# A change to a kernel

A Trainium2 kernel in Tile. Each change is traced through the code before it is run; then its result is given, and at the end why.

## The reference

~~~python
import jax, jax.numpy as jnp
from jax import lax
import numpy as np
D_MODEL = 2048
BATCH = 1
SEQ = 256
DEPTH = 2
CTX_LEN = 256
GRID_W = 64
D_MIX = D_MODEL
HEAD_DIM = 128
ATTN_W = D_MIX // 2
N_HEADS = ATTN_W // HEAD_DIM
N_KV_HEADS = 2
GQA_GROUP = N_HEADS // N_KV_HEADS
KV_W = N_KV_HEADS * HEAD_DIM
POOL_W = D_MIX // 4
POOL_WINDOWS = (2, 4, 8, 16)
POOL_GROUPS = len(POOL_WINDOWS)
POOL_GC = POOL_W // POOL_GROUPS
FOURIER_W = D_MIX - ATTN_W - POOL_W
FOURIER_GROUPS = 4
FOURIER_GC = FOURIER_W // FOURIER_GROUPS
OFF_Q = 0
OFF_K = OFF_Q + ATTN_W
OFF_V = OFF_K + KV_W
OFF_POOL = OFF_V + KV_W
OFF_FOURIER = OFF_POOL + POOL_W
OFF_GATE = OFF_FOURIER + FOURIER_W
IN_W = OFF_GATE + D_MIX
Q_BLOCK = 128
ROPE_THETA = 10000.0
AXIS_ROT = HEAD_DIM // 2
EPS = 1e-6
kernel_name = "hybrid_gqa_pool_fourier_prefix_dit"
def rmsnorm(x, g):
    xf = x.astype(jnp.float32)
    y = xf * lax.rsqrt(jnp.mean(xf * xf, axis=-1, keepdims=True) + EPS)
    return (y * g.astype(jnp.float32)).astype(x.dtype)
def axial_rope_tables(n):
    rows_count = n // GRID_W
    row = jnp.broadcast_to(jnp.arange(rows_count, dtype=jnp.float32)[:, None], (rows_count, GRID_W)).reshape(-1)
    col = jnp.broadcast_to(jnp.arange(GRID_W, dtype=jnp.float32)[None, :], (rows_count, GRID_W)).reshape(-1)
    inv = ROPE_THETA ** (-jnp.arange(0, AXIS_ROT, 2, dtype=jnp.float32) / AXIS_ROT)
    ang = jnp.stack([row[:, None] * inv, col[:, None] * inv], axis=1)
    return jnp.cos(ang), jnp.sin(ang)
def apply_axial_rope(x, cos, sin):
    B, N, H, _ = x.shape
    xr = x.astype(jnp.float32).reshape(B, N, H, 2, 2, AXIS_ROT // 2)
    x1, x2 = xr[..., 0, :], xr[..., 1, :]
    c = cos[None, :, None]
    s = sin[None, :, None]
    out = jnp.stack([x1 * c - x2 * s, x2 * c + x1 * s], axis=-2)
    return out.reshape(B, N, H, HEAD_DIM).astype(x.dtype)
def attend(qg, keys, vals):
    s = jnp.einsum('bqkgd,bskd->bkgqs', qg, keys, preferred_element_type=jnp.float32) * (HEAD_DIM ** -0.5)
    p = jax.nn.softmax(s, axis=-1).astype(vals.dtype)
    return jnp.einsum('bkgqs,bskd->bqkgd', p, vals)
def latent_attention(q, k, v, kc, vc):
    B, N = q.shape[:2]
    keys = jnp.concatenate([kc, k], axis=1)
    vals = jnp.concatenate([vc, v], axis=1)
    nb = N // Q_BLOCK
    qb = q.reshape(B, nb, Q_BLOCK, N_KV_HEADS, GQA_GROUP, HEAD_DIM).transpose(1, 0, 2, 3, 4, 5)
    o = lax.map(lambda qi: attend(qi, keys, vals), qb)
    return o.transpose(1, 0, 2, 3, 4, 5).reshape(B, N, ATTN_W)
def context_attention(qc, kc, vc):
    B, C = qc.shape[:2]
    qg = qc.reshape(B, C, N_KV_HEADS, GQA_GROUP, HEAD_DIM)
    return attend(qg, kc, vc).reshape(B, C, ATTN_W)
def multiscale_pool(u, pool_w, pool_scale):
    B, N, _ = u.shape
    uf = u.astype(jnp.float32).reshape(B, N, POOL_GROUPS, POOL_GC)
    cs = jnp.concatenate([jnp.zeros((B, 1, POOL_GROUPS, POOL_GC), jnp.float32), jnp.cumsum(uf, axis=1)], axis=1)
    t = jnp.arange(N, dtype=jnp.int32)
    outs = []
    for gi, win in enumerate(POOL_WINDOWS):
        lo = jnp.clip(t - win // 2, 0, N - 1)
        hi = jnp.clip(t + (win - win // 2) - 1, 0, N - 1)
        cnt = (hi - lo + 1).astype(jnp.float32)
        csg = cs[:, :, gi]
        win_sum = jnp.take(csg, hi + 1, axis=1) - jnp.take(csg, lo, axis=1)
        outs.append(win_sum / cnt[None, :, None] - uf[:, :, gi])
    pooled = jnp.stack(outs, axis=2).astype(u.dtype)
    y = jnp.einsum('bngc,gcd->bngd', pooled, pool_w).reshape(B, N, POOL_W)
    return y * pool_scale
def fourier_mix(u, fourier_w):
    B, N, _ = u.shape
    uf = u.astype(jnp.float32).reshape(B, N, FOURIER_GROUPS, FOURIER_GC)
    f = jnp.fft.fft2(uf, axes=(1, 3), norm='ortho').real.astype(u.dtype)
    return jnp.einsum('bngc,gcd->bngd', f, fourier_w).reshape(B, N, FOURIER_W)
def split_proj(p):
    return (p[..., OFF_Q:OFF_K], p[..., OFF_K:OFF_V], p[..., OFF_V:OFF_POOL],
            p[..., OFF_POOL:OFF_FOURIER], p[..., OFF_FOURIER:OFF_GATE], p[..., OFF_GATE:])
def merge_branches(att, u_pool, u_four, g, pool_w, pool_scale, fourier_w, w_out):
    mixed = jnp.concatenate([att, multiscale_pool(u_pool, pool_w, pool_scale), fourier_mix(u_four, fourier_w)], axis=-1)
    return (mixed * jax.nn.silu(g)) @ w_out
def setup_inputs(seed: int = 0) -> dict:
    key = jax.random.key(seed)
    ks = jax.random.split(key, 20)
    f32 = jnp.float32
    nrm = lambda k, shape: jax.random.normal(k, shape, f32)
    return {
        "x": nrm(ks[0], (BATCH, SEQ, D_MODEL)),
        "c": nrm(ks[1], (BATCH, D_MODEL)),
        "ctx": nrm(ks[2], (BATCH, CTX_LEN, D_MODEL)),
        "c_ctx": nrm(ks[3], (D_MODEL,)),
        "ada_w": nrm(ks[4], (DEPTH, D_MODEL, 3 * D_MODEL)) * (0.5 * D_MODEL ** -0.5),
        "ada_b": nrm(ks[5], (DEPTH, 3 * D_MODEL)) * 0.01,
        "norm_g": 1.0 + 0.02 * nrm(ks[6], (DEPTH, D_MODEL)),
        "w_in": nrm(ks[7], (DEPTH, D_MODEL, IN_W)) * (D_MODEL ** -0.5),
        "q_norm_g": 1.0 + 0.02 * nrm(ks[8], (DEPTH, HEAD_DIM)),
        "k_norm_g": 1.0 + 0.02 * nrm(ks[9], (DEPTH, HEAD_DIM)),
        "pool_w": nrm(ks[10], (DEPTH, POOL_GROUPS, POOL_GC, POOL_GC)) * (POOL_GC ** -0.5),
        "pool_scale": 1.0 + 0.02 * nrm(ks[11], (DEPTH, POOL_W)),
        "fourier_w": nrm(ks[12], (DEPTH, FOURIER_GROUPS, FOURIER_GC, FOURIER_GC)) * (FOURIER_GC ** -0.5),
        "w_out": nrm(ks[13], (DEPTH, D_MIX, D_MODEL)) * (D_MIX ** -0.5),
        "final_norm_g": 1.0 + 0.02 * nrm(ks[14], (D_MODEL,)),
    }
def reference(x, c, ctx, c_ctx, ada_w, ada_b, norm_g, w_in, q_norm_g, k_norm_g,
              pool_w, pool_scale, fourier_w, w_out, final_norm_g):
    B, N, _ = x.shape
    C = ctx.shape[1]
    cos, sin = axial_rope_tables(N)
    xc = ctx
    for l in range(DEPTH):
        last = l == DEPTH - 1
        shift, scale, gate = jnp.split(jax.nn.silu(c) @ ada_w[l] + ada_b[l], 3, axis=-1)
        shift_c, scale_c, gate_c = jnp.split(jax.nn.silu(c_ctx) @ ada_w[l] + ada_b[l], 3, axis=-1)
        h = rmsnorm(x, norm_g[l]) * (1.0 + scale[:, None]) + shift[:, None]
        hc = rmsnorm(xc, norm_g[l]) * (1.0 + scale_c) + shift_c
        if last:
            pkv = hc @ w_in[l][:, OFF_K:OFF_POOL]
            kc, vc = pkv[..., :KV_W], pkv[..., KV_W:]
        else:
            qc, kc, vc, upc, ufc, gc = split_proj(hc @ w_in[l])
        kc = rmsnorm(kc.reshape(B, C, N_KV_HEADS, HEAD_DIM), k_norm_g[l])
        vc = vc.reshape(B, C, N_KV_HEADS, HEAD_DIM)
        q, k, v, up, uf, g = split_proj(h @ w_in[l])
        q = apply_axial_rope(rmsnorm(q.reshape(B, N, N_HEADS, HEAD_DIM), q_norm_g[l]), cos, sin)
        k = apply_axial_rope(rmsnorm(k.reshape(B, N, N_KV_HEADS, HEAD_DIM), k_norm_g[l]), cos, sin)
        v = v.reshape(B, N, N_KV_HEADS, HEAD_DIM)
        att = latent_attention(q, k, v, kc, vc)
        out = merge_branches(att, up, uf, g, pool_w[l], pool_scale[l], fourier_w[l], w_out[l])
        x_new = x + gate[:, None] * out
        if not last:
            qc = rmsnorm(qc.reshape(B, C, N_HEADS, HEAD_DIM), q_norm_g[l])
            attc = context_attention(qc, kc, vc)
            outc = merge_branches(attc, upc, ufc, gc, pool_w[l], pool_scale[l], fourier_w[l], w_out[l])
            xc = xc + gate_c * outc
        x = x_new
    return rmsnorm(x, final_norm_g)
_drawn_inputs = setup_inputs
def setup_inputs(seed=0):
    import zlib
    import numpy as np
    out = dict(_drawn_inputs(seed))
    spreads = {}
    factors = {'ctx': 5.366,
     'ada_b': 8.0,
     'norm_g': 8.0,
     'q_norm_g': 8.0,
     'k_norm_g': 8.0,
     'pool_scale': 8.0,
     'final_norm_g': 2.787}
    for name, (base, spread) in spreads.items():
        noise = np.random.default_rng([zlib.crc32(name.encode()), seed]).standard_normal(out[name].shape)
        drawn = base * np.exp(spread * noise) if base else spread * noise
        out[name] = __import__('jax').numpy.asarray(drawn.astype(out[name].dtype))
    for name, factor in factors.items():
        out[name] = (out[name] * factor).astype(out[name].dtype)
    return out
~~~

## The kernel

This version passes the check below. Lines that stand in the diff are not repeated here, as marked.

~~~python
import math
from contextlib import ExitStack
import numpy as np
import concourse.bacc as bacc
import concourse.bass as bass
import concourse.tile as tile
from concourse import mybir
from concourse._compat import with_exitstack
from concourse.bass_utils import run_bass_kernel_spmd
F32 = mybir.dt.float32
F32R = mybir.dt.float32r
I32 = mybir.dt.int32
BF16 = mybir.dt.bfloat16
AF = mybir.ActivationFunctionType
ALU = mybir.AluOpType
AX = mybir.AxisListType
P = 128
D = 2048
KT = D // P
N = 256
C = 256
T = N + C
# ... lines 23 to 28 stand in the diff
    ctx: ExitStack,
    tc: tile.TileContext,
    xT: bass.AP,
    vec: bass.AP,
    cb: bass.AP,
    ada0: bass.AP,
    adar: bass.AP,
# ... lines 36 to 41 stand in the diff
    rope: bass.AP,
    band: bass.AP,
    icnt: bass.AP,
    dft: bass.AP,
    cc: bass.AP,
    sel: bass.AP,
    ident: bass.AP,
    out: bass.AP,
):
    nc = tc.nc
    V, S, G, PE = nc.vector, nc.scalar, nc.gpsimd, nc.tensor
    const = ctx.enter_context(tc.tile_pool(name="const", bufs=1))
# ... lines 54 to 67 stand in the diff
        return f"{s}_{count[0]}"
    def t2(s, shape=(P, 512), dt=F32):
        return t2p.tile(list(shape), dt, tag="t2", name=name(s))
    def mmt():
        return mm.tile([P, 512], F32, tag="mm", name=name("mm"))
    def smt():
        return sm.tile([P, 512], F32, tag="sm", name=name("sm"))
    vt = const.tile([P, VW], F32, name="vt")
    nc.sync.dma_start(vt, vec)
    xk = []
    for g in range(4):
        a = ap_.tile([P, 4, T], F32, tag=f"A{g}", name=f"x0_{g}")
        nc.sync.dma_start(a, xT[:, 4 * g : 4 * g + 4])
        xk.append(a)
    idt = const.tile([P, P], F32, name="idt")
    nc.sync.dma_start(idt, ident)
    selt = const.tile([P, 2], F32, name="selt")
    nc.sync.dma_start(selt, sel)
    ones = const.tile([P, P], F32, name="ones")
    V.memset(ones, 1.0)
    epst = const.tile([P, 1], F32, name="epst")
    V.memset(epst, EPS)
    acc = const.tile([P, 64, 2, 2], F32, name="acc")
    V.memset(acc, 0.0)
    ab = [const.tile([P, 2, KT, 2], F32, name=f"ab{l}") for l in range(2)]
    gate = [const.tile([P, KT, 2], F32, name=f"gate{l}") for l in range(2)]
    adab = vt[:, VB : VB + 96]
    ng = vt[:, VG : VG + 32]
    fg = vt[:, VF : VF + 16]
    psc = vt[:, VS : VS + 8]
    def silu(dst, src, tmp):
        S.activation(tmp, src, AF.Tanh, scale=0.5)
        V.tensor_scalar(tmp, tmp, 1.0, 0.5, op0=ALU.add, op1=ALU.mult)
        V.tensor_mul(dst, tmp, src)
    def split(src, hi, lo):
        S.copy(hi, src)
        V.tensor_sub(lo, src, hi.bitcast(F32))
    def wpiece(ap, shape):
        raw = wp.tile(list(shape), F32, tag="raw", name=name("raw"))
        nc.sync.dma_start(raw, ap)
        hi = wp.tile(list(shape), F32R, tag="whi", name=name("whi"))
# ... lines 109 to 124 stand in the diff
                t = t2("cbtmp")
                silu(cbt[:, v, 512 * j : 512 * j + 512], cbt[:, v, 512 * j : 512 * j + 512], t)
# ... lines 127 to 140 stand in the diff
    def fill(n=1):
        for _ in range(n):
            if next(ada, None) is not None:
                done[0] += 1
    def fill_to(n):
        while done[0] < n:
            fill()
    def ada_cols(dst, u0, b0):
        n = KT
        V.tensor_add(dst, acc[:, u0 : u0 + n, 0, :], acc[:, u0 : u0 + n, 1, :])
        V.tensor_add(dst, dst, adab[:, b0 : b0 + n].unsqueeze(2).to_broadcast([P, n, 2]))
# ... lines 152 to 159 stand in the diff
    def rsqrt_small(ss, n, final):
        v = sp.tile([P, n], F32, tag="nv", name=name("nv"))
        V.tensor_scalar(v, ss, 1.0 / P, EPS, op0=ALU.mult, op1=ALU.add)
        y = sp.tile([P, n], F32, tag="ny", name=name("ny"))
        t = sp.tile([P, n], F32, tag="nt", name=name("nt"))
        yi, vi = y.bitcast(I32), v.bitcast(I32)
        V.tensor_scalar(yi, vi, 1, None, op0=ALU.logical_shift_right)
        V.tensor_scalar(yi, yi, -1, 0x5F3759DF, op0=ALU.mult, op1=ALU.add)
        for i in range(3):
            f = final if i == 2 else 1.0
            V.scalar_tensor_tensor(t, v, -0.5 * f, y, op0=ALU.mult, op1=ALU.mult)
            V.tensor_mul(t, t, y)
            V.scalar_tensor_tensor(y, t, 1.5 * f, y, op0=ALU.add, op1=ALU.mult)
        return y
    class H:
# ... lines 175 to 187 stand in the diff
            for j in range(2):
                k = 2 * kk + j
                PE.matmul(a, h.hi[k][:, c], hi[:, j], start=(k == 0), stop=False)
                PE.matmul(a, h.hi[k][:, c], lo[:, j], start=False, stop=False)
                PE.matmul(a, h.lo[k][:, c], hi[:, j], start=False, stop=(k == KT - 1))
    def b_chunk(l, ch, h, ntt, nfill):
        accs = [mmt() for _ in range(ntt)]
        for kk in range(8):
            hi, lo = wpiece(wb[l, ch, kk], (P, 2, 512))
            b_piece(h, accs, kk, hi, lo)
            fill(nfill)
        return accs
    def a_tile(w, h, order, nt, nfill):
        a = mmt()
        for half in range(2):
            hi, lo = wpiece(w[half], (P, 8, P))
            for j in range(8):
                k = order[half * 8 + j]
                st, en = half == 0 and j == 0, half == 1 and j == 7
                PE.matmul(a[:, :nt], hi[:, j], h.hi[k][:, :nt], start=st, stop=False)
                PE.matmul(a[:, :nt], hi[:, j], h.lo[k][:, :nt], start=False, stop=False)
                PE.matmul(a[:, :nt], lo[:, j], h.hi[k][:, :nt], start=False, stop=en)
# ... lines 210 to 219 stand in the diff
        nc.sync.dma_start(pwt, pw[l])
# ... lines 221 to 234 stand in the diff
                V.scalar_tensor_tensor(
# ... lines 236 to 265 stand in the diff
        rt = t2("rope", (P, 2, 2, P))
        nc.sync.dma_start(rt, rope)
        gc = const.tile([P, 2, P], F32, tag="gc", name=name("gc"))
        V.tensor_copy(gc, gt[:, 0:4:2])
        tabs = []
        for w in range(2):
            tb = const.tile([P, 2, 2, P], F32, tag=f"tab{w}", name=name("tab"))
            for i in range(2):
                V.tensor_mul(tb[:, i], rt[:, i], gt[:, 2 * w + i].unsqueeze(1).to_broadcast([P, 2, P]))
            tabs.append(tb)
        return gc, tabs
    def norm_rope(raws, nh, col, tabs, w, final):
        ntt = len(raws)
        ss = sp.tile([P, ntt, nh], F32, tag="ss", name=name("ss"))
        for i, (tt, r) in enumerate(raws):
            sq = t2("sq", (P, nh, P))
            S.activation(sq, r[:, col : col + nh * P].rearrange("p (h d) -> p h d", d=P), AF.Square)
            V.tensor_reduce(ss[:, i], sq, axis=AX.X, op=ALU.add)
        y = rsqrt_small(ss.rearrange("p a b -> p (a b)"), ntt * nh, final)
        gc, tb = tabs[0], tabs[1][w]
        for i, (tt, r) in enumerate(raws):
            qn = t2("qn", (P, nh, P))
            V.tensor_mul(
                qn, r[:, col : col + nh * P].rearrange("p (h d) -> p h d", d=P),
                y[:, i * nh : i * nh + nh].unsqueeze(2).to_broadcast([P, nh, P]),
            )
            qo = t2("qo", (P, nh, P))
            if tt >= 2:
                V.tensor_mul(qo, qn, gc[:, w].unsqueeze(1).to_broadcast([P, nh, P]))
            else:
                tm = t2("tm", (P, nh, P))
                V.tensor_mul(qo, qn, tb[:, 0, tt].unsqueeze(1).to_broadcast([P, nh, P]))
                for hf in range(2):
                    shp = dict(a=2, b=2)
                    src = qn.rearrange("p h (a b c) -> p h a b c", **shp)[:, :, :, 1 - hf]
                    dst = tm.rearrange("p h (a b c) -> p h a b c", **shp)[:, :, :, hf]
                    tab = tb[:, 1, tt].rearrange("p (a b c) -> p a b c", **shp)[:, :, hf].unsqueeze(1).to_broadcast([P, nh, 2, 32])
                    V.tensor_mul(dst, src, tab)
                V.tensor_add(qo, qo, tm)
            yield tt, qo
    def evac_raw(accs):
        res = []
        for tt, a in enumerate(accs):
            r = t2("raw")
# ... lines 310 to 323 stand in the diff
                S.activation(p[:, :nk], s[:, :nk], AF.Exp, bias=nm[:, 0:1], accum_out=nm[:, 1:2])
                V.reciprocal(nm[:, 1:2], nm[:, 1:2])
                V.tensor_scalar(p[:, :nk], p[:, :nk], nm[:, 1:2], None, op0=ALU.mult)
                ps.append(p)
            o = smt()
            for i, kt in enumerate(kts):
# ... lines 330 to 339 stand in the diff
        off = 0 if l == 0 else N
        if l == 0:
            mixed = [None] * 4
            for g in range(4):
# ... lines 344 to 384 stand in the diff
        if l == 0:
            xs = [None] * 4
# ... lines 387 to 468 stand in the diff
    band = np.zeros((4, P, 2, N), np.float32)
    icnt = np.zeros((4, P, N), np.float32)
    for gi, win in enumerate(WINDOWS):
        lo = np.clip(t - win // 2, 0, N - 1)
        hi = np.clip(t + (win - win // 2) - 1, 0, N - 1)
        cnt = hi - lo + 1
        m = ((t[:, None] >= lo[None]) & (t[:, None] <= hi[None])).astype(np.float32)
        m[t, t] -= cnt
        band[gi] = m.reshape(2, P, N).transpose(1, 0, 2)
        icnt[gi] = (1.0 / cnt)[None]
    ang = 2 * np.pi * (np.outer(t, t) % N) / N
    d = np.concatenate([np.cos(ang), np.sin(ang)], 1).astype(np.float32)
    dft = d.reshape(2, P, 512).transpose(1, 0, 2)
    e = np.arange(P)
    an = 2 * np.pi * (np.outer(e, e) % P) / P
    cc = np.stack([np.cos(an), -np.sin(an)], 1).astype(np.float32)
    f4 = np.float32
    inv = (f4(10000.0) ** (-np.arange(0, 64, 2, dtype=f4) / f4(64))).astype(f4)
    row = (t // 64).astype(f4)
    col = (t % 64).astype(f4)
    ag = np.stack([row[:, None] * inv, col[:, None] * inv], 1).astype(f8)
    c4 = np.stack([np.cos(ag), np.cos(ag)], 2).reshape(N, P)
# ... lines 491 to 498 stand in the diff
        np.asarray(a) for a in (x, c, ctx, c_ctx, ada_w, ada_b, norm_g, w_in, q_norm_g, k_norm_g, pool_w, pool_scale, fourier_w, w_out, final_norm_g)
    )
    def cols(a):
        return a.reshape(-1, P).T
    t = {}
    t["xT"] = np.concatenate([x[0], ctx[0]], 0).T.reshape(KT, P, T).transpose(1, 0, 2)
    cv = np.stack([c[0], c_ctx], 0)
    t["vec"] = np.concatenate(
        [cols(ada_b), cols(norm_g), cols(final_norm_g), cols(pool_scale), cv.reshape(2, KT, P).transpose(2, 1, 0).reshape(P, 2 * KT)], 1
    )
    t["cb"] = np.broadcast_to(cv[None], (P, 2, D))
    a0 = ada_w[0, :, : 2 * D].reshape(8, 2, P, 2, 8, 256)
    t["ada0"] = a0.transpose(4, 0, 2, 1, 3, 5).reshape(8, 8, P, 2, 512)
    ar = np.concatenate([ada_w[0, :, 2 * D :], ada_w[1]], 1)
    t["adar"] = ar.reshape(2, 1024, 64, P).transpose(2, 0, 3, 1)
# ... lines 514 to 519 stand in the diff
        return g.reshape(2, 2, 2, 32)[:, :, ::-1].reshape(2, P)
    gq = np.stack([q_norm_g, sw(q_norm_g), k_norm_g, sw(k_norm_g)], 1)
    t["gqk"] = np.broadcast_to(gq[:, None], (2, P, 4, P))
    t["pw"] = pool_w.transpose(0, 2, 1, 3)
# ... lines 524 to 530 stand in the diff
    feeds, args = {}, {}
    for n in _NAMES:
        a = arrays[n]
        feeds[f"in_{n}"] = a
        args[n] = nc.dram_tensor(f"in_{n}", a.shape, mybir.dt.from_np(a.dtype), kind="ExternalInput").ap()
    args["out"] = nc.dram_tensor("out_0", (P, KT, N), F32, kind="ExternalOutput").ap()
    with tile.TileContext(nc) as tc:
        backbone(tc, **args)
    r = run_bass_kernel_spmd(nc, [feeds], core_ids=[0])
    y = r.results[0]["out_0"]
    return np.ascontiguousarray(y.transpose(2, 1, 0)).reshape(1, N, D)
~~~

## The check

Each version is built for the chip and then run in the instruction-level simulator with its race detector on. The run must end, and the outputs must be finite and agree with the reference within bounds. A version can fail by a data race, a semaphore race, a deadlock, NaN or inf, wrong values, a read of memory that it has not written, or a refusal by the build. The simulator fills memory that was never written with NaN and refuses most reads of bytes that still belong to an earlier tile. Tile gives a tile its slot at its first write; tiles of one tag take their slots in the order in which the code first writes them, while other ready work may be reordered; a deadlock over slots is found when the kernel is built. The race detector takes semaphore waits and drains, with what follows from them, as order. Queue order serves between TensorE's matmuls and transposes, except in the row-tile case below; on another engine it does not order a compute instruction's write after an earlier compute instruction's read, whatever the distance. It also counts as data races, when nothing orders them, two engines on one PSUM bank and 32-partition quadrant, reads included; two matmuls from different row tiles of one tiling mode into one bank and quadrant; and two Pool instructions in which different Q7 cores both read or both write the same 16 partitions, the cores being counted from each operand's start partition. A wait on an engine's compute instruction covers its earlier compute instructions. Most reads of SBUF or PSUM bytes last written under another tensor's name are refused, padding included.

## Change 1, to the kernel above

~~~diff
--- before.py
+++ after.py
@@ -23,6 +23,7 @@
 NH = 8
 EPS = 1e-6
 WINDOWS = (2, 4, 8, 16)
+LOW = -400
 VB, VG, VF, VS, VC, VW = 0, 96, 128, 144, 152, 184
 @with_exitstack
 def backbone(
@@ -36,6 +37,7 @@
     wb: bass.AP,
     wg: bass.AP,
     wo: bass.AP,
+    wgs: bass.AP,
     gqk: bass.AP,
     pw: bass.AP,
     fw: bass.AP,
@@ -54,14 +56,11 @@
     hp = ctx.enter_context(tc.tile_pool(name="hp", bufs=1))
     ap_ = ctx.enter_context(tc.tile_pool(name="ap", bufs=1))
     wp = ctx.enter_context(tc.tile_pool(name="wp", bufs=3))
-    rp = ctx.enter_context(tc.tile_pool(name="rp", bufs=2))
-    t2p = ctx.enter_context(tc.tile_pool(name="t2p", bufs=8))
-    f4p = ctx.enter_context(tc.tile_pool(name="f4p", bufs=3))
-    q8p = ctx.enter_context(tc.tile_pool(name="q8p", bufs=2))
-    kvp = ctx.enter_context(tc.tile_pool(name="kvp", bufs=1))
+    t2p = ctx.enter_context(tc.tile_pool(name="t2p", bufs=9))
     sp = ctx.enter_context(tc.tile_pool(name="sp", bufs=4))
     mm = ctx.enter_context(tc.tile_pool(name="mm", bufs=4, space=bass.MemoryType.PSUM))
     sm = ctx.enter_context(tc.tile_pool(name="sm", bufs=4, space=bass.MemoryType.PSUM))
+    late = {}
     count = [0]
     def name(s):
         count[0] += 1
@@ -109,16 +108,8 @@
         lo = wp.tile(list(shape), F32R, tag="wlo", name=name("wlo"))
         split(raw, hi, lo)
         return hi, lo
-    cs = q8p.tile([P, KT, P], F32R, tag="q8", name="cs")
-    V.memset(cs.bitcast(F32), 0.0)
-    csil = const.tile([P, 2 * KT], F32, name="csil")
-    ctmp = const.tile([P, 2 * KT], F32, name="ctmp")
-    silu(csil, vt[:, VC : VC + 2 * KT], ctmp)
-    csv = csil.rearrange("p (k v) -> p k v", v=2)
-    S.copy(cs[:, :, 0:2], csv)
-    V.tensor_sub(cs[:, :, 2:4], csv, cs[:, :, 0:2].bitcast(F32))
-    cbt = const.tile([P, 2, D], F32, name="cbt")
     def load_cb():
+        cbt = late["cbt"]
         nc.sync.dma_start(cbt, cb)
         for v in range(2):
             for j in range(4):
@@ -127,14 +118,16 @@
     def ada_units():
         for u in range(64):
             for h in range(2):
-                raw = rp.tile([P, 1024], F32, tag="araw", name=name("araw"))
-                nc.sync.dma_start(raw, adar[u, h])
-                for v in range(2 if u < 48 else 1):
-                    junk = rp.tile([P, 1024], BF16, tag="ajunk", bufs=1, name=name("ajunk"))
-                    V.scalar_tensor_tensor(
-                        junk, raw, 1.0, cbt[:, v, 1024 * h : 1024 * h + 1024],
-                        op0=ALU.mult, op1=ALU.mult, accum_out=acc[:, u, h, v : v + 1],
-                    )
+                rp, cbt = late["rp"], late["cbt"]
+                with tc.high_priority(offset=LOW):
+                    raw = rp.tile([P, 1024], F32, tag="araw", name=name("araw"))
+                    nc.sync.dma_start(raw, adar[u, h])
+                    for v in range(2 if u < 48 else 1):
+                        junk = rp.tile([P, 1024], BF16, tag="ajunk", bufs=1, name=name("ajunk"))
+                        V.scalar_tensor_tensor(
+                            junk, raw, 1.0, cbt[:, v, 1024 * h : 1024 * h + 1024],
+                            op0=ALU.mult, op1=ALU.mult, accum_out=acc[:, u, h, v : v + 1],
+                        )
                 yield u
     ada = ada_units()
     done = [0]
@@ -152,8 +145,7 @@
     def scale_cols(dst, l):
         V.tensor_scalar(dst, dst, 1.0, None, op0=ALU.add)
         V.tensor_mul(dst, dst, ng[:, l * KT : (l + 1) * KT].unsqueeze(2).to_broadcast([P, KT, 2]))
-    def rstd_row(ss, nt):
-        r = t2("rstd", (P, nt))
+    def rstd_row(ss, r):
         S.activation(r, ss, AF.Sqrt, bias=epst, scale=1.0 / D)
         V.reciprocal(r, r)
         return r
@@ -175,13 +167,14 @@
         def __init__(self, nt, tag):
             self.hi = [hp.tile([P, nt], F32R, tag=f"hh{k}", name=name(tag + "h")) for k in range(KT)]
             self.lo = [hp.tile([P, nt], F32R, tag=f"hl{k}", name=name(tag + "l")) for k in range(KT)]
-    def make_h(h, k, x, rstd, l):
+    def make_h(h, k, x, rstd, l, vs=(0, 1)):
         xn = t2("xn", (P, T))
-        V.tensor_mul(xn, x, rstd)
-        for v in range(2):
+        al = slice(vs[0] * N, vs[-1] * N + N)
+        V.tensor_mul(xn[:, al], x[:, al], rstd[:, al])
+        for v in vs:
             c = slice(v * N, v * N + N)
             V.tensor_scalar(xn[:, c], xn[:, c], ab[l][:, 1, k, v : v + 1], ab[l][:, 0, k, v : v + 1], op0=ALU.mult, op1=ALU.add)
-        split(xn, h.hi[k], h.lo[k])
+        split(xn[:, al], h.hi[k][:, al], h.lo[k][:, al])
     def b_piece(h, accs, kk, hi, lo):
         for tt, a in enumerate(accs):
             c = slice(tt * P, tt * P + P)
@@ -210,10 +203,15 @@
             fill(nfill)
         return a
     def evac_tok(accs, ntt, ncol=512):
-        u = q8p.tile([P, 4, 512], F32, tag="q8", name=name("u"))
+        hi = late["q8"].tile([P, 4, 512], F32R, tag="q8", name=name("uh"))
+        lo = late["q8"].tile([P, 4, 512], F32R, tag="q8", name=name("ul"))
         for tt in range(ntt):
-            S.copy(u[:, tt], accs[tt])
-        return u
+            split(accs[tt], hi[:, tt], lo[:, tt])
+        return hi, lo
+    def mm3(o, ah, al, bh, bl, start=True, stop=True):
+        PE.matmul(o, ah, bh, start=start, stop=False)
+        PE.matmul(o, ah, bl, start=False, stop=False)
+        PE.matmul(o, al, bh, start=False, stop=stop)
     def pool_branch(l, u, mixed, off, nst):
         nt = nst * N
         pwt = t2("pw", (P, 4, P))
@@ -221,14 +219,20 @@
         for g in range(4):
             bt = t2("band", (P, 2, N))
             nc.sync.dma_start(bt, band[g])
+            br = t2("bandr", (P, 2, N), F32R)
+            S.copy(br, bt)
             it = t2("icnt", (P, N))
             nc.sync.dma_start(it, icnt[g])
             z = smt()
             for s in range(nst):
                 for mt in range(2):
-                    PE.matmul(z[:, s * N : s * N + N], u[:, 2 * s + mt, g * P : g * P + P], bt[:, mt], start=mt == 0, stop=mt == 1)
+                    for i in range(2):
+                        PE.matmul(
+                            z[:, s * N : s * N + N], u[i][:, 2 * s + mt, g * P : g * P + P], br[:, mt],
+                            start=mt == 0 and i == 0, stop=mt == 1 and i == 1,
+                        )
             zs = t2("z", (P, nt))
-            V.tensor_copy(zs, z[:, :nt])
+            S.copy(zs, z[:, :nt])
             y = smt()
             PE.matmul(y[:, :nt], pwt[:, g], zs, start=True, stop=True)
             for s in range(nst):
@@ -236,30 +240,38 @@
                     mixed[2][:, g, off + s * N : off + s * N + N], y[:, s * N : s * N + N], psc[:, l * 4 + g : l * 4 + g + 1], it,
                     op0=ALU.mult, op1=ALU.mult,
                 )
+    def f4(s, shape):
+        return late["f4"].tile(list(shape), F32R, tag="f4", name=name(s))
     def fourier_branch(l, u, mixed, off, nst):
         nt = nst * N
         fwt = t2("fw", (P, 512))
         nc.sync.dma_start(fwt, fw[l])
         cct = t2("cct", (P, 2, P))
         nc.sync.dma_start(cct, cc)
-        dt_ = f4p.tile([P, 2, 512], F32, tag="f4", name=name("dft"))
-        nc.sync.dma_start(dt_, dft)
-        fab = f4p.tile([P, 2, 4, P], F32, tag="f4", name=name("fab"))
+        dr = wp.tile([P, 2, 512], F32, tag="raw", name=name("dft"))
+        nc.sync.dma_start(dr, dft)
+        dh, dl = f4("dh", (P, 2, 512)), f4("dl", (P, 2, 512))
+        split(dr, dh, dl)
+        fh, fl = f4("fh", (P, 2, 512)), f4("fl", (P, 2, 512))
         for i in range(2):
             f = smt()
             PE.matmul(f, cct[:, i], fwt, start=True, stop=True)
-            S.activation(fab[:, i].rearrange("p g d -> p (g d)"), f, AF.Copy, scale=1.0 / math.sqrt(N * P))
+            fs = 1.0 / math.sqrt(N * P)
+            S.activation(fh[:, i], f, AF.Copy, scale=fs)
+            V.scalar_tensor_tensor(fl[:, i], f, fs, fh[:, i].bitcast(F32), op0=ALU.mult, op1=ALU.subtract)
         for g in range(4):
-            pt = f4p.tile([P, 2, nst, N], F32, tag="f4", name=name("pf"))
+            c = slice(g * P, g * P + P)
+            y = smt()
             for s in range(nst):
                 z = smt()
                 for mt in range(2):
-                    PE.matmul(z, u[:, 2 * s + mt, g * P : g * P + P], dt_[:, mt], start=mt == 0, stop=mt == 1)
-                S.copy(pt[:, :, s], z.rearrange("p (i n) -> p i n", i=2))
-            y = smt()
-            for i in range(2):
-                PE.matmul(y[:, :nt], fab[:, i, g], pt[:, i].rearrange("p s n -> p (s n)"), start=i == 0, stop=i == 1)
-            V.tensor_copy(mixed[3][:, g, off : off + nt], y[:, :nt])
+                    mm3(z, u[0][:, 2 * s + mt, c], u[1][:, 2 * s + mt, c], dh[:, mt], dl[:, mt], mt == 0, mt == 1)
+                zh, zl = t2("zh", (P, 512), F32R), t2("zl", (P, 512), F32R)
+                split(z, zh, zl)
+                for i in range(2):
+                    ci = slice(i * N, i * N + N)
+                    mm3(y[:, s * N : s * N + N], fh[:, i, c], fl[:, i, c], zh[:, ci], zl[:, ci], i == 0, i == 1)
+            S.copy(mixed[3][:, g, off : off + nt], y[:, :nt])
     def rope_tables(l):
         gt = t2("gqk", (P, 4, P))
         nc.sync.dma_start(gt, gqk[l])
@@ -310,14 +322,17 @@
             S.copy(r, a)
             res.append((tt, r))
         return res
-    def attention(g, qT, kT, vt_, mixed, off, ntt):
+    def attention(g, qT, kT, vv, mixed, off, ntt):
         for qt in range(ntt):
             kts = range(4) if qt < 2 else range(2, 4)
             k0, nk = kts[0] * P, len(kts) * P
+            c = slice(qt * P, qt * P + P)
+            ck = slice(k0, k0 + nk)
+            cg = slice(g * P, g * P + P)
             ps = []
             for h in range(4):
                 s = smt()
-                PE.matmul(s[:, :nk], qT[:, h, qt * P : qt * P + P], kT[:, g, k0 : k0 + nk], start=True, stop=True)
+                mm3(s[:, :nk], qT[0][:, h, c], qT[1][:, h, c], kT[0][:, g, ck], kT[1][:, g, ck])
                 nm = sp.tile([P, 2], F32, tag="nm", bufs=8, name=name("nm"))
                 V.tensor_reduce(nm[:, 0:1], s[:, :nk], axis=AX.X, op=ALU.max, negate=True)
                 p = t2("p")
@@ -330,10 +345,10 @@
                 tp = smt()
                 for h in range(4):
                     PE.transpose(tp[:, h * P : h * P + P], ps[h][:, i * P : i * P + P], idt)
-                pt = t2("pt")
-                (S.copy if i % 2 else V.tensor_copy)(pt, tp)
-                PE.matmul(o, vt_[:, kt, g * P : g * P + P], pt, start=i == 0, stop=i == len(kts) - 1)
-            V.tensor_copy(mixed[g][:, :, off + qt * P : off + qt * P + P], o.rearrange("p (h n) -> p h n", h=4))
+                ph, pl = t2("pth", (P, 512), F32R), t2("ptl", (P, 512), F32R)
+                split(tp, ph, pl)
+                mm3(o, vv[0][:, kt, cg], vv[1][:, kt, cg], ph, pl, i == 0, i == len(kts) - 1)
+            S.copy(mixed[g][:, :, off + qt * P : off + qt * P + P], o.rearrange("p (h n) -> p h n", h=4))
     def layer(l, h, xs, chunk0):
         nst = 2 if l == 0 else 1
         nt, ntt = nst * N, 2 * nst
@@ -344,41 +359,48 @@
                 mixed[g] = ap_.tile([P, 4, T], F32, tag=f"A{g}", name=name("mix"))
         else:
             mixed = xs
-        accs = chunk0()
+        accs, early = chunk0()
         tabs = rope_tables(l)
         u = evac_tok(accs, ntt)
+        eg = {m: gate_evac(a, nt) for m, a in early.items()}
         pool_branch(l, u, mixed, off, nst)
+        def gated(m, th):
+            mx = mixed[m // 4][:, m % 4, off : off + nt]
+            V.scalar_tensor_tensor(mx, mx, 0.5, th, op0=ALU.mult, op1=ALU.mult)
+        for m, th in eg.items():
+            gated(m, th)
         u = evac_tok(b_chunk(l, 1, h, ntt, 1), ntt)
         fourier_branch(l, u, mixed, off, nst)
         accs = b_chunk(l, 2, h, 4, 1)
-        kraw = evac_raw(accs)
-        kT = kvp.tile([P, 2, T], F32, tag="kT", name=name("kT"))
-        vv = kvp.tile([P, 4, 2 * P], F32, tag="vv", name=name("vv"))
-        for tt, r in kraw:
-            V.tensor_copy(vv[:, tt], r[:, 256:512])
+        kT = f4("kh", (P, 2, T)), f4("kl", (P, 2, T))
+        vv = f4("vh", (P, 4, 2 * P)), f4("vl", (P, 4, 2 * P))
+        kraw = []
+        for tt, a in enumerate(accs):
+            r = t2("kraw", (P, 256))
+            S.copy(r, a[:, 0:256])
+            kraw.append((tt, r))
+            split(a[:, 256:512], vv[0][:, tt], vv[1][:, tt])
         for tt, ko in norm_rope(kraw, 2, 0, tabs, 1, 1.0):
             tp = smt()
             for hh in range(2):
                 PE.transpose(tp[:, hh * P : hh * P + P], ko[:, hh], idt)
-            V.tensor_copy(kT[:, :, tt * P : tt * P + P], tp[:, : 2 * P].rearrange("p (h n) -> p h n", h=2))
+            c = slice(tt * P, tt * P + P)
+            split(tp[:, : 2 * P].rearrange("p (h n) -> p h n", h=2), kT[0][:, :, c], kT[1][:, :, c])
         for g in range(2):
             accs = b_chunk(l, 3 + g, h, ntt, 1)
             qraw = evac_raw(accs)
-            qT = q8p.tile([P, 4, T], F32, tag="q8", name=name("qT"))
+            qT = [late["q8"].tile([P, 4, T], F32R, tag="q8", name=name("qT")) for _ in range(2)]
             for tt, qo in norm_rope(qraw, 4, 0, tabs, 0, P ** -0.5):
                 tp = smt()
                 for hh in range(4):
                     PE.transpose(tp[:, hh * P : hh * P + P], qo[:, hh], idt)
-                S.copy(qT[:, :, tt * P : tt * P + P], tp.rearrange("p (h n) -> p h n", h=4))
+                c = slice(tt * P, tt * P + P)
+                split(tp.rearrange("p (h n) -> p h n", h=4), qT[0][:, :, c], qT[1][:, :, c])
             attention(g, qT, kT, vv, mixed, off, ntt)
         korder = list(range(8, 16)) + list(range(8))
-        for i, m in enumerate(korder):
-            a = a_tile(wg[l, m], h, list(range(KT)), nt, 1)
-            th = t2("th", (P, nt))
-            S.activation(th, a[:, :nt], AF.Tanh, scale=0.5)
-            V.scalar_tensor_tensor(th, th, 1.0, a[:, :nt], op0=ALU.add, op1=ALU.mult)
-            mx = mixed[m // 4][:, m % 4, off : off + nt]
-            V.scalar_tensor_tensor(mx, mx, 0.5, th, op0=ALU.mult, op1=ALU.mult)
+        for m in korder:
+            if m not in eg:
+                gated(m, gate_evac(a_tile(wg[l, m], h, list(range(KT)), nt, 1), nt))
         m = H(nt, "m")
         for k in korder:
             split(mixed[k // 4][:, k % 4, off : off + nt], m.hi[k], m.lo[k])
@@ -387,82 +409,124 @@
             for g in (2, 3, 0, 1):
                 xs[g] = ap_.tile([P, 4, T], F32, tag=f"A{g}", name=name("x1"))
                 nc.sync.dma_start(xs[g], xT[:, 4 * g : 4 * g + 4])
-        g0 = 0 if l == 0 else 48
         fill_to(32 if l == 0 else 128)
-        ada_cols(gate[l], g0, l * 48 + 32)
-        if l == 0:
-            pass
-        accv = t2("ssacc", (P, nt))
-        ss = None
-        for k in range(KT):
-            a = a_tile(wo[l, k], m, korder, nt, 1)
-            for s in range(nst):
+        ada_cols(gate[l], 0 if l == 0 else 48, l * 48 + 32)
+        accv = const.tile([P, nt], F32, tag="accv", name=name("accv"))
+        rstd = const.tile([P, nt], F32, tag="rstd", name=name("rstd"))
+        def finish(k, a, ss_):
+            n0, n1 = ss_[0] * N, ss_[-1] * N + N
+            for s in ss_:
                 x = xs[k // 4][:, k % 4, s * N : s * N + N]
-                V.scalar_tensor_tensor(x, a[:, s * N : s * N + N], gate[l][:, k, s : s + 1], x, op0=ALU.mult, op1=ALU.add)
-            x = xs[k // 4][:, k % 4, :nt]
-            sq = t2("sq", (P, nt))
+                V.scalar_tensor_tensor(x, a[:, s * N - n0 : s * N - n0 + N], gate[l][:, k, s : s + 1], x, op0=ALU.mult, op1=ALU.add)
+            x = xs[k // 4][:, k % 4, n0:n1]
+            sq = t2("sq", (P, nt))[:, n0:n1]
             S.activation(sq, x, AF.Square)
             if k == 0:
-                V.tensor_copy(accv, sq)
+                V.tensor_copy(accv[:, n0:n1], sq)
             elif k < KT - 1:
-                V.tensor_add(accv, accv, sq)
+                V.tensor_add(accv[:, n0:n1], accv[:, n0:n1], sq)
             else:
-                ss = smt()
-                PE.matmul(ss[:, :nt], ones, accv, start=True, stop=False)
-                PE.matmul(ss[:, :nt], ones, sq, start=False, stop=True)
-        return xs, rstd_row(ss[:, :nt], nt)
-    ss = smt()
-    for k in range(KT):
-        sq = t2("sq")
-        S.activation(sq, xk[k // 4][:, k % 4], AF.Square)
-        PE.matmul(ss, ones, sq, start=k == 0, stop=k == KT - 1)
-    rstd = rstd_row(ss, T)
+                ss = smt()[:, : n1 - n0]
+                PE.matmul(ss, ones, accv[:, n0:n1], start=True, stop=False)
+                PE.matmul(ss, ones, sq, start=False, stop=True)
+                rstd_row(ss, rstd[:, n0:n1])
+            if l == 1:
+                S.activation(x, x, AF.Copy, scale=fg[:, k : k + 1])
+        for k in range(KT - nst + 1):
+            finish(k, a_tile(wo[l, k], m, korder, nt, 1), range(nst))
+        if l == 0:
+            k = KT - 1
+            ws = [wpiece(wo[l, k, half], (P, 8, P)) for half in range(2)]
+            for s in range(2):
+                a = mmt()
+                c = slice(s * N, s * N + N)
+                for half, (hi, lo) in enumerate(ws):
+                    for j in range(8):
+                        kk = korder[half * 8 + j]
+                        mm3(a[:, :N], hi[:, j], lo[:, j], m.hi[kk][:, c], m.lo[kk][:, c], half + j == 0, half * 8 + j == 15)
+                finish(k, a, (s,))
+        return xs, rstd
+    def gate_evac(a, nt):
+        th = t2("th", (P, nt))
+        S.activation(th, a[:, :nt], AF.Tanh, scale=0.5)
+        V.scalar_tensor_tensor(th, th, 1.0, a[:, :nt], op0=ALU.add, op1=ALU.mult)
+        return th
     h0 = H(T, "h")
+    NE = 3
     def startup():
-        accs = [mmt() for _ in range(4)]
-        for j in range(8):
-            a = smt()
-            for kk in range(8):
-                hi, lo = wpiece(ada0[j, kk], (P, 2, 512))
+        st = tc.tile_pool(name="st", bufs=8)
+        with st as st:
+            cs = st.tile([P, KT, 32], F32, tag="cs", bufs=1, name="cs")
+            V.memset(cs, 0.0)
+            ctmp = st.tile([P, 2 * KT], F32, tag="ctmp", bufs=1, name="ctmp")
+            cv = vt[:, VC : VC + 2 * KT]
+            S.activation(ctmp, cv, AF.Tanh, scale=0.5)
+            V.tensor_scalar(ctmp, ctmp, 1.0, 0.5, op0=ALU.add, op1=ALU.mult)
+            V.tensor_mul(cs[:, :, 0:2], ctmp.rearrange("p (k v) -> p k v", v=2), cv.rearrange("p (k v) -> p k v", v=2))
+            rstd = st.tile([P, T], F32, tag="rstd", bufs=1, name="rstd0")
+            ss = smt()
+            for k in range(KT):
+                sq = t2("sq")
+                S.activation(sq, xk[k // 4][:, k % 4], AF.Square)
+                PE.matmul(ss, ones, sq, start=k == 0, stop=k == KT - 1)
+            rstd_row(ss, rstd)
+            accs = [mmt() for _ in range(4)]
+            early = {8 + i: smt() for i in range(NE)}
+            for j in range(8):
+                a = smt()
+                for kk in range(8):
+                    raw = st.tile([P, 2, 512], F32, tag="a0", name=name("a0"))
+                    nc.sync.dma_start(raw, ada0[j, kk])
+                    for i in range(2):
+                        k = 2 * kk + i
+                        g = k % 4
+                        PE.matmul(a[32 * g : 32 * g + 32], cs[:, k], raw[:, i], start=k < 4, stop=k >= 12, tile_position=(0, 32 * g))
+                ev = t2("ev")
+                S.copy(ev, a)
+                for q in range(4):
+                    PE.matmul(a[:, 2 * q : 2 * q + 2], ev[:, q * P : q * P + P], selt, start=True, stop=True)
+                for w in range(2):
+                    dst = ab[0][:, w, 2 * j : 2 * j + 2]
+                    b0 = w * KT + 2 * j
+                    V.tensor_add(
+                        dst, a[:, 4 * w : 4 * w + 4].rearrange("p (k v) -> p k v", v=2),
+                        adab[:, b0 : b0 + 2].unsqueeze(2).to_broadcast([P, 2, 2]),
+                    )
+                    if w == 1:
+                        V.tensor_scalar(dst, dst, 1.0, None, op0=ALU.add)
+                        V.tensor_mul(dst, dst, ng[:, 2 * j : 2 * j + 2].unsqueeze(2).to_broadcast([P, 2, 2]))
                 for i in range(2):
-                    k = 2 * kk + i
-                    PE.matmul(a, cs[:, k], hi[:, i], start=k == 0, stop=False)
-                    PE.matmul(a, cs[:, k], lo[:, i], start=False, stop=k == KT - 1)
-            ev = t2("ev")
-            S.copy(ev, a)
-            col = smt()
-            for q in range(4):
-                PE.matmul(col[:, 2 * q : 2 * q + 2], ev[:, q * P : q * P + P], selt, start=True, stop=True)
-            for w in range(2):
-                dst = ab[0][:, w, 2 * j : 2 * j + 2]
-                b0 = w * KT + 2 * j
-                V.tensor_add(
-                    dst, col[:, 4 * w : 4 * w + 4].rearrange("p (k v) -> p k v", v=2),
-                    adab[:, b0 : b0 + 2].unsqueeze(2).to_broadcast([P, 2, 2]),
-                )
-                if w == 1:
-                    V.tensor_scalar(dst, dst, 1.0, None, op0=ALU.add)
-                    V.tensor_mul(dst, dst, ng[:, 2 * j : 2 * j + 2].unsqueeze(2).to_broadcast([P, 2, 2]))
-            for i in range(2):
-                k = 2 * j + i
-                make_h(h0, k, xk[k // 4][:, k % 4], rstd, 0)
-            hi, lo = wpiece(wb[0, 0, j], (P, 2, 512))
-            b_piece(h0, accs, j, hi, lo)
+                    k = 2 * j + i
+                    make_h(h0, k, xk[k // 4][:, k % 4], rstd, 0)
+                hi, lo = wpiece(wb[0, 0, j], (P, 2, 512))
+                b_piece(h0, accs, j, hi, lo)
+                hi, lo = wpiece(wgs[j], (P, 2, NE * P))
+                for i in range(2):
+                    k = 2 * j + i
+                    for e in range(NE):
+                        c = slice(e * P, e * P + P)
+                        mm3(early[8 + e], hi[:, i, c], lo[:, i, c], h0.hi[k], h0.lo[k], k == 0, k == KT - 1)
+        late["q8"] = ctx.enter_context(tc.tile_pool(name="q8p", bufs=2))
+        late["f4"] = ctx.enter_context(tc.tile_pool(name="f4p", bufs=4))
+        late["rp"] = ctx.enter_context(tc.tile_pool(name="rp", bufs=2))
+        cbp = ctx.enter_context(tc.tile_pool(name="cbp", bufs=1))
+        late["cbt"] = cbp.tile([P, 2, D], F32, name="cbt")
         load_cb()
-        return accs
+        return accs, early
     xs, rstd = layer(0, h0, None, startup)
     fill_to(96)
     ada_cols(ab[1][:, 0], 16, 48)
     ada_cols(ab[1][:, 1], 32, 64)
     scale_cols(ab[1][:, 1], 1)
     h1 = H(T, "h")
-    for k in range(KT):
-        make_h(h1, k, xs[k // 4][:, k % 4], rstd, 1)
-    xs, rstd = layer(1, h1, xs, lambda: b_chunk(1, 0, h1, 2, 1))
-    for k in range(KT):
-        o = t2("o", (P, N))
-        V.scalar_tensor_tensor(o, xs[k // 4][:, k % 4, :N], fg[:, k : k + 1], rstd, op0=ALU.mult, op1=ALU.mult)
-        nc.sync.dma_start(out[:, k], o)
+    for v in range(2):
+        for k in range(KT):
+            make_h(h1, k, xs[k // 4][:, k % 4], rstd, 1, (v,))
+    xs, rstd = layer(1, h1, xs, lambda: (b_chunk(1, 0, h1, 2, 1), {}))
+    for g in range(4):
+        o = xs[g][:, :, :N]
+        V.tensor_mul(o, o, rstd.unsqueeze(1).to_broadcast([P, 4, N]))
+        nc.sync.dma_start(out[:, 4 * g : 4 * g + 4], o)
 def _tables():
     f8 = np.float64
     t = np.arange(N)
@@ -491,8 +555,8 @@
     s4 = np.stack([-np.sin(ag), np.sin(ag)], 2).reshape(N, P)
     rope = np.stack([c4, s4]).astype(f4).reshape(2, 2, P, P).transpose(2, 0, 1, 3)
     sel = np.zeros((P, 2), f4)
-    sel[[0, 2], 0] = 1
-    sel[[1, 3], 1] = 1
+    sel[0::32, 0] = 1
+    sel[1::32, 1] = 1
     return dict(rope=rope, band=band, icnt=icnt, dft=dft, cc=cc, sel=sel, ident=np.eye(P, dtype=f4))
 def _layout(x, c, ctx, c_ctx, ada_w, ada_b, norm_g, w_in, q_norm_g, k_norm_g, pool_w, pool_scale, fourier_w, w_out, final_norm_g):
     x, c, ctx, c_ctx, ada_w, ada_b, norm_g, w_in, q_norm_g, k_norm_g, pool_w, pool_scale, fourier_w, w_out, final_norm_g = (
@@ -514,6 +578,7 @@
     wb = np.concatenate([w_in[:, :, 1536:2560], w_in[:, :, 1024:1536], w_in[:, :, 0:1024]], 2)
     t["wb"] = wb.reshape(2, 8, 2, P, 5, 512).transpose(0, 4, 1, 3, 2, 5)
     t["wg"] = w_in[:, :, 2560:].reshape(2, 2, 8, P, KT, P).transpose(0, 4, 1, 3, 2, 5)
+    t["wgs"] = w_in[0, :, 2560 + 1024 : 2560 + 1024 + 384].reshape(8, 2, P, 384).transpose(0, 2, 1, 3)
     wo = np.concatenate([w_out[:, 1024:], w_out[:, :1024]], 1)
     t["wo"] = wo.reshape(2, 2, 8, P, KT, P).transpose(0, 4, 1, 3, 2, 5)
     def sw(g):
@@ -524,7 +589,7 @@
     t["fw"] = fourier_w.transpose(0, 2, 1, 3).reshape(2, P, 512)
     t.update(_tables())
     return {n: np.ascontiguousarray(a) for n, a in t.items()}
-_NAMES = ["xT", "vec", "cb", "ada0", "adar", "wb", "wg", "wo", "gqk", "pw", "fw", "rope", "band", "icnt", "dft", "cc", "sel", "ident"]
+_NAMES = ["xT", "vec", "cb", "ada0", "adar", "wb", "wg", "wo", "wgs", "gqk", "pw", "fw", "rope", "band", "icnt", "dft", "cc", "sel", "ident"]
 def kernel(**inputs):
     arrays = _layout(**inputs)
     nc = bacc.Bacc("TRN2", target_bir_lowering=False, num_devices=1, dynamic_dma_scratch_size=1024)
~~~

### Trace

1. The hunks in order.
   - `LOW` is added, with a new input `wgs`.
   - Pools `rp`, `f4p`, `q8p` open late and `kvp` is gone. `t2p` goes from 8 to 9 slots.
   - `cs` and `cbt` move, and ada units get a negative priority offset.
   - `rstd_row` writes a given tile, and `make_h` takes halves.
   - `evac_tok` gives an F32R hi/lo pair. `mm3` serves Fourier, attention and the early gates.
   - k, v and q become pairs in tags `f4` and `q8`.
   - Gates 8, 9, 10 are computed in startup.
   - `finish` splits the last `wo` tile in layer 0 and folds `fg` in layer 1.
   - Startup uses four column tiles on fp32 ada weights, from pool `st`.
   - `sel` becomes stride 32, and the output goes out as four DMAs.

2. Does `wgs` match its use? `reshape(8, 2, P, 384).transpose(0, 2, 1, 3)` gives [8, P, 2, 384], so `wgs[j]` row i is k = 2j+i. The columns begin at 2560+1024, which is gate tile m = 8, and 384 is NE*P. `mm3(early[8+e], hi, lo, h0.hi[k], h0.lo[k], k == 0, k == KT-1)` starts once and stops once per bank. The name is in `_NAMES` and in the signature. It matches.

3. Column tiles: `a[32*g : 32*g+32]`, g = k % 4, `start=k < 4`, `stop=k >= 12`. k=0..3 start quadrants 0..3, k=7 adds to quadrant 3, and k=12..15 end them. Do starts clear each other? The Trainium skill's PSUM page states that first_mm clears the bank only on the quadrants written, so they do not. All four have row position 0, so no two row tiles share the bank. The moving operand is 512 wide, one bank. `cs` is zero in columns 2..31, so each quadrant holds c and c_ctx sums in rows 0 and 1 and zeros below. All 128 rows of `ev` are written, and `sel[0::32,0]`, `sel[1::32,1]` add the four quadrants.

4. `PE.matmul(a[:, 2*q:2*q+2], ev..., selt)` reuses bank `a`. `ev` is a full read of `a` and the matmuls consume `ev`, which orders them behind the copy. Each q starts and stops on its own two columns, and cleared bits of completed columns do no harm. The sums stand.

5. Tag `sm`, four slots, first writes in order: ss, a0, early 8, 9, 10, a1. ss is released after the Sqrt read, so early 10 takes its slot. a1 needs a0's slot, free after the `ab` additions. At j=7, three early tiles plus one `a` fill four slots. Could the next smt wait on a cycle? `gate_evac` for all three comes before `pool_branch`, and it needs only `t2`, so the slots free. `mm` holds four accs, released by `evac_tok`. No cycle.

6. Tag `t2`, nine slots. In `pool_branch`: three `th`, `pw`, then band, bandr, icnt, z, which is eight. Allocation comes from a free pool, so long-lived `th` tiles do not block rotation. q path: four raws, qn, qo, tm, which is seven. Attention: four p with ph and pl, six. Fourier: fw, cct, zh, zl. It closes.

7. Tags `q8` (2) and `f4` (4). evac takes hi and lo, and the second pair waits for the first branch's matmuls. `f4` holds dh, dl, fh, fl, then kh, kl, vh, vl, all 2*512*4 = 4096 B. The earlier users need nothing from the later ones. The tile `dft` borrows wp `raw` at 4096 B, equal to that tag's size. No wait turns back.

8. Space, near the limit, in bytes.
   - const: vt 736, idt 512, ones 512, selt and epst 64, acc 1024, ab 512, gate 256, gc 1024, tabs 4096, accv and rstd 4096 = 12832.
   - hp 65536, ap 32768, wp 36864, t2 18432, sp 1280. Base 167712.
   - Late: q8 16384, f4 16384, rp 10240, cbp 16384 = 59392. Total 227104.

   The SBUF page's 224 KiB is 229376; less the 1024 scratch asked for, 228352. It fits, by a little over 1,000. The page's 208 KiB figure assumes a 16 KiB scratch; the passing version sums to 225312, consistent with the smaller scratch. `st` is 32768+2048+128+2048 = 36992, under the late pools.

9. Are late pools read before they exist? `late["rp"]` and `late["cbt"]` are looked up inside the generator, whose first `fill` is in chunk 1, after startup returns. `load_cb` runs after `cbp` opens. `st` closes before those pools open, and Tile orders reused bytes. The lowered priority delays ada work, but `ada_cols` reads `acc`, so it waits for the writers. How the builder treats a negative offset is not printed.

10. Pool and Fourier values. Band entries are small integers, so rounding them once to F32R loses nothing, and u is fed as hi and lo. `fl = f*fs - fh` is the remainder of the scaled f, with one PSUM input. In `y[:, s*N:...]`, group s=0 is complete before s=1's start clears the bits. `fh[:, i, c]` equals the old `fab[:, i, g]`, and `zh[:, ci]` the old half i. The values agree.

11. Splits from PSUM: `S.copy(hi, src)` then `V.tensor_sub(lo, src, hi)`. The second reads `hi`, so the two PSUM readers of one bank are ordered, and VectorE has one PSUM operand. The last bank users, ScalarE for `mixed[0]`, `mixed[1]` and `mixed[3]`, are under Tile's bank tracking.

12. Early gates: `gated` runs after `pool_branch` wrote `mixed[2][:, 0..2]`. The later loop skips m = 8, 9, 10, so each gate is applied once. In layer 1 `eg` is empty and all sixteen are done.

13. `finish`. Layer 0: k = 0..14 over both halves, then k=15 with s=0 and s=1. For s=1, n0=256, `a[:, 0:256]` is read, and `accv[:, 256:512]` and `sq[:, 256:512]` are both written. `rstd` halves are filled separately and `make_h` with (v,) reads only its half, `xn[:, al]` included. Layer 1: k = 0..15, the square is taken before `S.activation(x, x, AF.Copy, scale=fg...)`, so the sum uses unscaled x. The final product is x*fg*rstd. A [P,1] scale is a legal ScalarE operand by the skill's ScalarE page.

14. k/v/q: `kraw` is (P,256), read at col 0 for two heads. v comes from `a[:, 256:512]`. All four token tiles of kT and vv are written before attention reads them. In layer 1 q has two tiles and only columns 0..255 are read.

15. Weighed: no fault was found. The riskiest new access is the four-quadrant accumulation in one bank, closed by the per-quadrant clear and `start=k < 4`. The space margin and the negative priority leave some doubt. The forecast is a pass.

Verdict before the run: it passes the check (chance of passing: 83 in 100).

### Result

The version passed the check.

## Why change 1 passed

A near version gave wrong values:

~~~text
output 0 (1, 256, 2048): relative error 5.250e-01 (under 2e-2 is asked for); farthest at (0, 173, 532): -13.050081253051758 for 4.0926923751831055
~~~

From that version to this one:

~~~diff
--- before.py
+++ after.py
@@ -556,6 +556,6 @@
     rope = np.stack([c4, s4]).astype(f4).reshape(2, 2, P, P).transpose(2, 0, 1, 3)
     sel = np.zeros((P, 2), f4)
-    sel[[0, 2], 0] = 1
-    sel[[1, 3], 1] = 1
+    sel[0::32, 0] = 1
+    sel[1::32, 1] = 1
     return dict(rope=rope, band=band, icnt=icnt, dft=dft, cc=cc, sel=sel, ident=np.eye(P, dtype=f4))
 def _layout(x, c, ctx, c_ctx, ada_w, ada_b, norm_g, w_in, q_norm_g, k_norm_g, pool_w, pool_scale, fourier_w, w_out, final_norm_g):
~~~

The sum most easily broken is the one over k in startup. The line `PE.matmul(a[32 * g : 32 * g + 32], cs[:, k], raw[:, i], ...)` with `g = k % 4` leaves four partial sums in four quadrants. The vector c stands in rows 0, 32, 64 and 96, and c_ctx in rows 1, 33, 65 and 97. The other rows are zero, since `V.memset(cs, 0.0)` clears columns 2 to 31 of each k. The matmul of `ev` with `selt` must add exactly those rows, and `sel[0::32, 0] = 1` with `sel[1::32, 1] = 1` does so.

The near version kept `sel[[0, 2], 0]` and `sel[[1, 3], 1]`, which served the old layout of hi in rows 0 and 1 and lo in rows 2 and 3. Under the new layout rows 2 and 3 are zero, so only k = 0, 4, 8 and 12 count. Layer 0's shift and scale lose three quarters of their terms. That is finite and ordered, which matches the message: relative error 5.250e-01 with no NaN or race.

The deciding rule, that the selector must match the rows, comes from the code. That the four starts do not clear each other comes from the Trainium skill's PSUM page: the bits are cleared per bank and written quadrant.

The trace in hindsight. The forecast was right. Step 3 decided it: it placed the partial sums by quadrant, noted the zero columns of `cs`, and checked that the strided `sel` adds all four. The space sums recount: 227104 bytes against about 228,200, a margin of a little over 1,000, and 225312 for the passing version. Step 8 infers the limit from the requested scratch, and step 9 leaves the treatment of `LOW` to the builder. The result settles both doubts as far as the build and simulator go; a chip run is not run.

To carry over. When a change spreads a matmul's partial sums over column tiles, list the PSUM rows that then hold data, and check that the selector which adds them, here a host-built table far from the matmul, names exactly those rows.
